# A change to a kernel

A Trainium2 kernel in raw Bass. Each change is traced through the code before it is run; then its result is given, and at the end why.

## The inputs

From the reference program:

~~~python
D_MODEL = 1024
BATCH = 1
SEQ = 512
DEPTH = 2
DEC_BATCH = 8
DEC_SEQ = 1
PAST_LEN = 2048
PAGE_SIZE = 128
N_A = DEPTH // 2
N_B = DEPTH - N_A
MIX_W = D_MODEL
MEM_W = D_MODEL // 4
TOK_W = MIX_W - MEM_W
H_A = 6
DH_A = TOK_W // H_A
H_B = 6
DV_B = TOK_W // H_B
DQK_B = DV_B // 2
H_M = 4
DH_M = MEM_W // H_M
N_MEM = 256
CHUNK = 128
Q_BLOCK = 128
N_GROUPS = 4
EXP_PER_GROUP = 4
N_EXPERTS = N_GROUPS * EXP_PER_GROUP
TOP_K_IN_GROUP = 2
D_EXPERT = D_MODEL // 4
ALPHA = (2.0 * DEPTH) ** 0.25
BETA = (8.0 * DEPTH) ** -0.25
LN_EPS = 1e-5
F32 = jnp.float32
A_SPLITS = (TOK_W, TOK_W, TOK_W, TOK_W, H_A, H_A, MEM_W)
B_SPLITS = (2 * H_B * DQK_B, MEM_W)
KV_SPLITS = (2 * H_B * DQK_B, H_B * DV_B)
A_IN = sum(A_SPLITS)
B_IN = sum(B_SPLITS)
KV_W = sum(KV_SPLITS)
kernel_name = 'yoco_mlstm_diffattn_hmoe_step'
~~~

The reference program's inputs, by name, type and shape:

~~~text
x_prompt: float32 [1, 512, 1024]
x_sample: float32 [8, 1, 1024]
mem_prompt: float32 [1, 256, 1024]
cache_mem_k: float32 [2, 8, 256, 4, 64]
cache_mem_v: float32 [2, 8, 256, 4, 64]
state_mlstm_C: float32 [1, 8, 6, 128, 128]
state_mlstm_n: float32 [1, 8, 6, 128]
state_mlstm_m: float32 [1, 8, 6]
cache_k: float32 [160, 128, 2, 6, 64]
cache_v: float32 [160, 128, 6, 128]
page_table: int32 [8, 16]
w_in_a: float32 [1, 1024, 3340]
b_igate: float32 [1, 6]
b_fgate: float32 [1, 6]
w_in_b: float32 [1, 1024, 1024]
lambda_qk: float32 [1, 4, 64]
subln_g: float32 [1, 128]
w_kv_shared: float32 [1024, 1536]
w_mem_kv: float32 [2, 1024, 512]
w_out: float32 [2, 1024, 1024]
ln_mix_g: float32 [2, 1024]
ln_mix_b: float32 [2, 1024]
ln_ffn_g: float32 [2, 1024]
ln_ffn_b: float32 [2, 1024]
w_group: float32 [2, 1024, 4]
b_group: float32 [2, 4]
w_router: float32 [2, 1024, 16]
b_router: float32 [2, 16]
w_e1: float32 [2, 16, 1024, 256]
w_e3: float32 [2, 16, 1024, 256]
w_e2: float32 [2, 16, 256, 1024]
~~~

## The kernel

This version passes the check below. Parts that the changes do not touch are left out, as marked.

~~~python
from contextlib import ExitStack
import numpy as np
import concourse.bass as bass
import concourse.mybir as mybir
F32 = mybir.dt.float32
I32 = mybir.dt.int32
U32 = mybir.dt.uint32
ALU = mybir.AluOpType
ACT = mybir.ActivationFunctionType
AX = mybir.AxisListType
P = 128
D = 1024
KC = D // P
SEQ = 512
NB = 8
TOK = SEQ + NB
HALF = TOK // 2
PT = SEQ // P
NT = PT + 1
H = 6
HM = 4
DM = 64
NMEM = 256
MT = NMEM // P
# ... lines 25 to 95 left out
        self.sem, self.n = sem, 0
# ... lines 97 to 100 left out
def build(nc, I, O, stop=None):
    ctx = ExitStack()
    with ctx:
        def sb(name, shape, dt=F32, c=ctx):
            return c.enter_context(nc.sbuf_tensor(name, shape, dt))
        def sem(name):
            return ctx.enter_context(nc.semaphore(name))
# ... lines 108 to 118 left out
        MEMV = sb("MEMV", [P, 2, MT, NMEM])
# ... lines 120 to 126 left out
        def at(name, offset, shape, dt=F32):
# ... lines 128 to 132 left out
        PB = [ctx.enter_context(nc.psum_tensor(f"bank{i}", [P, 512], F32)) for i in range(8)]
# ... lines 134 to 142 left out
        def store(eng, dst, src):
            stores[0] += 1
            eng.dma_start(dst, src).then_inc(out_done, 16)
# ... lines 146 to 158 left out
        def natural_unit(slab_n, t, outs, by, col=0, width=512, src=XT):
# ... lines 160 to 209 left out
        MKN = cat_all[:, H * TOK:H * TOK + 4 * NMEM].rearrange("p (l t n) -> p l t n", l=2, t=MT)[:, 0]
# ... lines 211 to 234 left out
        def feature_pair(n, c, dst, banks):
            return [dict(slab=n, m=P, w=HALF, by=("act", "dve")[i], bank=banks[i],
                         lhsT=lambda w, k: w[:, k, c * P:(c + 1) * P],
                         rhs=lambda w, k, i=i: XT[:, k, i * HALF:(i + 1) * HALF],
                         outs=[(lambda b: b[:, 0:HALF], dst[:, i * HALF:(i + 1) * HALF], ACT.Copy)]) for i in range(2)]
# ... lines 240 to 242 left out
        def row_units(n, by, outs, banks):
            return [dict(slab=n, m=P, w=256, by=by, bank=banks[t],
                         lhsT=lambda w, k, t=t: XT[:, k, t * P:(t + 1) * P], rhs=lambda w, k: w[:, k, :],
                         outs=[outs(t)]) for t in range(PT)]
# ... lines 247 to 251 left out
        def sample_unit(n, dsts, func, bank):
            return [dict(slab=n, m=NB, w=256, by="act", bank=bank, quarters=True,
                         lhsT=lambda w, k: XT[:, k, SEQ:TOK], rhs=lambda w, k: w[:, k, :],
                         outs=quarter_outs(256, dsts, [func] * 4))]
# ... lines 256 to 259 left out
        def mem_units(c, banks):
            dst = (MKN, MEMV[:, 0, :, :])[c]
            return [dict(slab=W_MEM[c], m=P, w=256, by=("act", "dve")[t], bank=banks[t],
                         lhsT=lambda w, k, t=t: MEMT[:, k, t * P:(t + 1) * P], rhs=lambda w, k: w[:, k, :],
                         outs=[(lambda b: b[:, 0:256], dst[:, t, :], ACT.Copy)]) for t in range(MT)]
# ... lines 265 to 297 left out
        with nc.Block() as block:
            @block.sync
            def _(sp):
# ... lines 301 to 309 left out
                def state_back(h):
                    sp.wait_ge(cb_new, h + 1)
                    sp.dma_start(O["C_s"][:, :, h, :].rearrange("b p d -> p b d"), CB[:, h % 2, :, :]).then_inc(state_out[h % 2], 16)
# ... lines 313 to 368 left out
                sp.dma_start(O["mem_k"][0].rearrange("(t p) d -> p t d", p=P), MKN).then_inc(keys_kept, 16)
# ... lines 370 to 383 left out
                                    last = nc.tensor.matmul(PB[u["bank"]][32 * j:32 * j + H, 0:HALF], WG[:, k, H * (j // 2):H * (j // 2) + H],
                                                            XT[:, k, (j % 2) * HALF:(j % 2 + 1) * HALF], start=(k == 0), stop=(k == KC - 1))
# ... lines 386 to 393 left out
                                    last = nc.tensor.matmul(PB[u["bank"]][32 * j:32 * j + NB, 0:64], u["lhsT"](w, k), u["rhs"](w, k)[:, j * 64:(j + 1) * 64],
                                                            start=(k == 0), stop=(k == KC - 1))
                                continue
                            last = nc.tensor.matmul(PB[u["bank"]][:, 0:u["w"]], u["lhsT"](w, k), u["rhs"](w, k),
                                                    start=(k == 0), stop=(k == KC - 1))
# ... lines 399 to 474 left out
            def _(act):
# ... lines 476 to 505 left out
                for h in range(H):
# ... lines 507 to 514 left out
                    nc.scalar.activation(CN[:, h, :], PB[7][:, 0:P + 1], ACT.Copy, scale=QSCALE).then_inc(cn_out, 1)
# ... lines 516 to 522 left out
                    nc.scalar.activation(CAT[:, h, 0:SEQ], PB[6][:, :], ACT.Copy).then_inc(tokt_out, 1)
                act.wait_ge(mk_done, 1)
                nc.scalar.activation(MEMKT[:, 0, :, :].rearrange("p a n -> p (a n)"), PB[4][:, :], ACT.Copy).then_inc(mk_evac, 1)
            @block.vector
            def _(dve):
# ... lines 528 to 535 left out
                                last = nc.vector.tensor_copy(dst, cut(PB[u["bank"]]))
# ... lines 537 to 557 left out
                ttt(SR[:, 1, :], IG[:, SEQ:TOK], SLM[:, 1, :], ALU.subtract).then_inc(gates_c, 1)
# ... lines 559 to 648 left out
        def memory_attention(l):
            with ExitStack() as st:
# ... lines 651 to 665 left out
                with nc.Block() as block:
                    @block.sync
                    def _(sp):
# ... lines 669 to 671 left out
                        if l == 0:
                            sp.wait_ge(cb_new, H)
                            sp.dma_start(O["C_s"][:, :, H - 1, :].rearrange("b p d -> p b d"), CB[:, (H - 1) % 2, :, :]).then_inc(state_out[(H - 1) % 2], 16)
# ... lines 675 to 683 left out
                    def _(pe):
                        def scores(hh):
                            if hh >= 2:
                                pe.wait_ge(ms_exp, b4 + hh - 1)
                            for t in range(PT):
                                last = nc.tensor.matmul(score_bank(hh, t), MQ[head_rows(hh), hh // 2, t * P:(t + 1) * P],
                                                        MEMKT[head_rows(hh), l, hh // 2, :], start=True, stop=True)
                            last.then_inc(ms_ready, 1)
# ... lines 692 to 703 left out
                        for hh in range(HM):
# ... lines 705 to 712 left out
                            if hh + 2 < HM:
                                scores(hh + 2)
# ... lines 715 to 719 left out
                            for m in range(MT):
                                last = nc.tensor.matmul(PB[6 + hh % 2][head_rows(hh), :], MEMV[:, l, m, hh * DM:(hh + 1) * DM],
# ... lines 722 to 744 left out
                    def _(act):
# ... lines 746 to 752 left out
                        for hh in range(HM):
# ... lines 754 to 756 left out
                            nc.scalar.activation(PMT[:, hh % 2, 1, :], PB[5][:, :], ACT.Copy).then_inc(mt_out, 1)
# ... lines 758 to 760 left out
                            nc.scalar.activation(CAT[head_rows(hh), H + hh // 2, 0:SEQ], PB[6 + hh % 2][head_rows(hh), :],
                                                 ACT.Copy).then_inc(mo_out, 1)
# ... lines 763 to 767 left out
                    def _(dve):
# ... lines 769 to 771 left out
                        for hh in range(HM):
                            last = nc.vector.tensor_copy(QM[head_rows(hh), hh // 2, :, hh], MQ[head_rows(hh), hh // 2, SEQ:TOK])
# ... lines 774 to 784 left out
                        def sample_heads():
# ... lines 786 to 796 left out
                            ttt(CAT[:, 0:H, SEQ:TOK], acc, rden, ALU.mult).then_inc(smp_done, 1)
# ... lines 798 to 841 left out
        kv_out = sem("kv_out")
# ... lines 843 to 864 left out
        def transpose_tile(nc, pe, t, n, turns=2):
            r = rows(t)
            pe.wait_ge(xn_ready, n + 1)
            if n >= turns:
                pe.wait_ge(xt_out, n + 1 - turns)
            for k in range(KC):
                last = nc.tensor.transpose(PB[4 + 2 * (n % turns) + k // 4][:, (k % 4) * P:(k % 4) * P + r],
                                           X[0:r, t, k * P:(k + 1) * P], const("ident", 0, r, 0, r))
            last.then_inc(xt_ready, 1)
        def transposed_out(nc, act, t, n, turns=2):
            r = rows(t)
            act.wait_ge(xt_ready, n + 1)
            for c in range(2):
                last = nc.scalar.activation(XT[:, 4 * c:4 * c + 4, t * P:t * P + r],
                                            PB[4 + 2 * (n % turns) + c][:, :].rearrange("p (k n) -> p k n", k=4)[:, :, 0:r], ACT.Copy)
# ... lines 880 to 885 left out
        W13 = at("W13", 0, [P, WRING, KC, 512])
# ... lines 887 to 892 left out
        XGT = xt_flat[:, 0:2 * D].rearrange("p (u k n) -> p u k n", u=2, k=KC)
# ... lines 894 to 909 left out
        WM1 = at("WM1", 4 * 16384, [P, 2, KC, 256])
        MEMT1 = at("MEMT1", 114688, [P, KC, NMEM])
        MKN1 = xt_flat[:, 3 * D:3 * D + 512].rearrange("p (t n) -> p t n", t=MT)
        def output_and_norm(l):
            with ExitStack() as st:
                GB = at(f"GBM{l}", 122880, [P, 2, D])
                LNS = at(f"LNSM{l}", 131072, [P, 2, 20])
                LT = at(f"LT{l}", 131232, [20, TOK])
# ... lines 918 to 922 left out
                with nc.Block() as block:
# ... lines 924 to 939 left out
                    def _(pe):
                        pe.wait_ge(wout_in, 32 * (l + 1))
                        for i in range(NT + 1):
                            if i < NT:
# ... lines 944 to 946 left out
                                for c in range(2):
                                    for k in range(KC):
                                        if t < PT:
                                            last = nc.tensor.matmul(PB[2 * (i % 2) + c][:, :], CAT[:, k, t * P:(t + 1) * P],
                                                                    w_out(c)[:, k, :], start=(k == 0), stop=(k == KC - 1))
                                            continue
                                        for j in range(4):
                                            last = nc.tensor.matmul(PB[2 * (i % 2) + c][32 * j:32 * j + NB, 0:P], CAT[:, k, SEQ:TOK],
                                                                    w_out(c)[:, k, j * P:(j + 1) * P], start=(k == 0), stop=(k == KC - 1))
# ... lines 956 to 958 left out
                        def logits(t):
                            out, at = (PB[2], t * P if t < PT else 3 * P) if t != PT - 1 else (PB[3], 0)
                            for k in range(KC):
                                last = nc.tensor.matmul(out[0:20, at:at + rows(t)], WR[:, l, k, :], XT[:, k, t * P:t * P + rows(t)],
                                                        start=(k == 0), stop=(k == KC - 1))
# ... lines 964 to 981 left out
                    def _(act):
                        for i, t in enumerate(ORDER):
                            deviation_step(nc, act, t, n0 + i, LNS)
                            if i == NT - 1:
                                act.wait_ge(lgt_ready, 2 * l + 1)
                                nc.scalar.activation(LT[:, 0:(PT - 1) * P], PB[2][0:20, 0:(PT - 1) * P], ACT.Copy)
                                nc.scalar.activation(LT[:, SEQ:TOK], PB[2][0:20, 3 * P:3 * P + NB], ACT.Copy).then_inc(lgt_out, 1)
# ... lines 989 to 991 left out
                        nc.scalar.activation(LT[:, (PT - 1) * P:SEQ], PB[3][0:20, 0:P], ACT.Copy).then_inc(lgt_out, 1)
                    @block.vector
                    def _(dve):
# ... lines 995 to 998 left out
                        for i, t in enumerate(ORDER):
                            dve.wait_ge(mm_ready, m0 + i + 1)
                            r = rows(t)
                            for c in range(2):
                                if t < PT:
                                    last = nc.vector.scalar_tensor_tensor(X[:, t, 512 * c:512 * c + 512], X[:, t, 512 * c:512 * c + 512],
                                                                          ALPHA, PB[2 * (i % 2) + c][:, :], ALU.mult, ALU.add)
                                    continue
# ... lines 1007 to 1016 left out
        XN = nc.dram_tensor("XN", (TOK, D), F32, kind="Internal").ap()
# ... lines 1018 to 1021 left out
        def route(l, R):
# ... lines 1023 to 1027 left out
            def on_sp(sp):
                if l == 0:
                    sp.wait_ge(mem1_out, 4)
                    sp.dma_start(O["mem_k"][1].rearrange("(t p) d -> p t d", p=P), MKN1).then_inc(mem1_kept, 16)
                    sp.dma_start(O["mem_v"][1].rearrange("(t p) d -> p t d", p=P), MEMV[:, 1, :, :]).then_inc(mem1_kept, 16)
            MEM1_BANKS = (0, 1, 5, 0)
            def on_pe(pe):
                def memory(n):
# ... lines 1036 to 1038 left out
                    for k in range(KC):
                        last = nc.tensor.matmul(PB[MEM1_BANKS[n]][:, 0:256], MEMT1[:, k, t * P:(t + 1) * P], WM1[:, c, k, :],
                                                start=(k == 0), stop=(k == KC - 1))
# ... lines 1042 to 1054 left out
                nc.tensor.matmul(PB[3][:, 0:NT * NE], const("before"), MS[:, 2, :, :].rearrange("p t e -> p (t e)"),
                                 start=True, stop=False)
# ... lines 1057 to 1075 left out
            def on_act(act):
                if l == 0:
                    for n in range(4):
                        c, t = divmod(n, MT)
                        act.wait_ge(mem1_ready, n + 1)
                        nc.scalar.activation((MKN1, MEMV[:, 1, :, :])[c][:, t, :], PB[MEM1_BANKS[n]][:, 0:256], ACT.Copy).then_inc(mem1_out, 1)
                if l == 0:
                    act.wait_ge(mem1_ready, 5)
                    nc.scalar.activation(MEMKT[:, 1, :, :].rearrange("p a n -> p (a n)"), PB[1][:, :], ACT.Copy).then_inc(mem1_out, 1)
# ... lines 1085 to 1243 left out
            return dict(sp=on_sp, pe=on_pe, act=on_act, weights_act=weights_on_act, pool=on_pool, dve=on_dve)
        def experts(l, R):
# ... lines 1246 to 1267 left out
            def on_pe(pe):
                def turn(g):
# ... lines 1270 to 1274 left out
                    for k in range(KC):
                        last = nc.tensor.transpose(PB[k // 4][:, (k % 4) * P:(k % 4 + 1) * P], XG[:, g % 3, k * P:(k + 1) * P], ident)
                    last.then_inc(xgt_ready, 1)
                def hidden(g):
# ... lines 1279 to 1285 left out
                    for k in range(KC):
                        for j in range(4):
                            last = nc.tensor.matmul(PB[2 + g % 2][32 * j:32 * j + 32, :], XGT[:, g % 2, k, 32 * j:32 * j + 32],
                                                    W13[:, LANES[l][g][j] % WRING, k, :],
                                                    start=(k == 0), stop=(k == KC - 1))
# ... lines 1291 to 1330 left out
            def on_act(act, between):
                def turned(g):
# ... lines 1333 to 1335 left out
                    nc.scalar.activation(XGT[:, g % 2, 0:4, :].rearrange("p k n -> p (k n)"), PB[0][:, :], ACT.Copy).then_inc(xgt_out, 1)
                def down(g):
# ... lines 1338 to 1342 left out
                    nc.scalar.activation(YB[g % 2][:, 0:512], PB[5][:, :], ACT.Copy).then_inc(y_out, 1)
# ... lines 1344 to 1384 left out
            return dict(sp=on_sp, pe=on_pe, act=on_act, dve=on_dve)
        def extra_tiles(l, R):
# ... lines 1387 to 1409 left out
            def on_pe(pe):
                def body(k, n):
                    pe.wait_ge(ov_hot, n + 1)
                    for c in range(KC):
# ... lines 1414 to 1419 left out
                    for c in range(KC):
                        last = nc.tensor.matmul(PB[2][0:OVR, :], XOT[:, c, :], W13[:, 0, c, :], start=(c == 0), stop=(c == KC - 1))
# ... lines 1422 to 1436 left out
            def on_act(act):
                def body(k, n):
                    act.wait_ge(ov_t, n + 1)
                    nc.scalar.activation(XOT[:, 0:4, :], PB[0][:, :].rearrange("p (k n) -> p k n", k=4)[:, :, 0:OVR], ACT.Copy).then_inc(ov_tc, 1)
# ... lines 1441 to 1443 left out
                    nc.scalar.activation(YO[:, 0:512], PB[5][0:OVR, :], ACT.Copy).then_inc(ov_yc, 1)
# ... lines 1445 to 1451 left out
                nc.scalar.activation(R["SW2"][0:1, 3, 0:1], R["SW2"][0:1, 3, 0:1], ACT.Copy).then_inc(y_all, 1)
# ... lines 1453 to 1474 left out
            return dict(sp=on_sp, pe=on_pe, act=on_act, dve=on_dve)
        ys_in = [sem(f"ys_in{t}") for t in range(NT)]
        sum_done, y_weighed = sem("sum_done"), sem("y_weighed")
        def combination(l, R):
# ... lines 1479 to 1494 left out
            def on_act(act, behind=None):
                def weigh(i):
# ... lines 1497 to 1499 left out
                    nc.scalar.activation(YG[0:r, i, 0, :], YG[0:r, i, 0, :], ACT.Copy, scale=WT2[0:r, 0, t:t + 1]).then_inc(y_weighed, 1)
# ... lines 1501 to 1561 left out
            return dict(sp=on_sp, pool=on_pool, act=on_act, dve=on_dve, first=n0)
        def feed_forward(l):
# ... lines 1564 to 1568 left out
            R = dict(LG=t("LG", [P, NT, 20]), GHV=t("GHV", [P, NT, 4]), T4=t("T4", [P, 2, NT, 4]), O5=t("O5", [P, 2, NT * 20]), M5=t("M5", [P, 2, NT * 5]),
# ... lines 1570 to 1590 left out
            return dict(sp=on_sp, pe=on_pe, act=on_act, pool=first["pool"], dve=on_dve), extra_tiles(l, R), combination(l, R)
# ... lines 1592 to 1610 left out
        WV = at("WV", 81920, [P, 3, KC, 256])
        Q12 = at("Q12", 81920, [P, H, TOK])
        K12 = at("K12", 94400, [P, H, TOK])
        VN = at("VN", 106880, [P, NT, TOKW])
        QD = at("QD", 122240, [P, H, NB, 32])
        KNEW = at("KNEW", 128384, [P, H, NB])
# ... lines 1617 to 1631 left out
        WT = at("WT", 73728, [P, 2, PT, P])
        PMT = at("PMT", 73728, [P, MT, SEQ])
        OMD = at("OMD", 77824, [P, TOKW])
        PPO = at("PPO", 80896, [P, 2, P])
        PSM = at("PSM", 122240, [P, 2, NMEM])
        PST = at("PST", 124288, [P, 2, MT * P])
# ... lines 1638 to 1651 stand in the diff
                return natural_unit(7 + c, t, [(lambda b: b[:, 0:256], VN[:, t, c * 256:(c + 1) * 256], ACT.Copy)], "act", width=256)
            return natural_unit(7 + c, PT, quarter_outs(256, [VN[0:NB, PT, c * 256 + j * 64:c * 256 + (j + 1) * 64] for j in range(4)], [ACT.Copy] * 4), "act", width=256)
        Q_AT = [(0, 1), (2, 1), (3, 1)]
        for c in range(3):
            units.append(dict(slab=c, place=Q_AT[c], m=NB, w=256, by="act", quarters=True,
                              lhsT=lambda w, k: XT[:, k, SEQ:TOK], rhs=lambda w, k: w[:, k, :],
                              outs=quarter_outs(256, [QSN[:, (c + 3 * (j // 2)) * P + 64 * (j % 2):(c + 3 * (j // 2)) * P + 64 * (j % 2) + 64] for j in range(4)], [ACT.Copy] * 4)))
        units += [value_unit(PT, c) for c in range(3)]
        TURNED = len(units)
        units.append(dict(by="dve", outs=[(lambda b, f=f, q=q: b[DM * q:DM * q + DM, NB * f:NB * f + NB],
                                           QD[DM * q:DM * q + DM, f, :, 2 * f + q], ACT.Copy) for f in range(H) for q in range(2)]))
# ... lines 1663 to 1665 left out
        units += feature_units(4, (1, 1), K12) + feature_units(5, (2, 2), K12) + feature_units(6, (3, 2), K12)
        K_ALL = len(units)
        units += feature_units(0, (0, 1), Q12)
        EARLY = len(units)
        units += feature_units(1, (1, 2), Q12)
        PAIR1 = len(units)
        units += feature_units(2, (0, 2), Q12)
# ... lines 1673 to 1677 left out
        for i, u in enumerate(units):
            u["bank"] = i % 4 if i < EARLY else 3
        follows = {U0 + 3: (1, 1), EARLY - 1: (2, 0), PAIR1 - 1: (3, 1)}
        act_by = lambda n: base_act + sum(u["by"] == "act" for u in units[:n])
        dve_by = lambda n: base_dve + sum(u["by"] == "dve" for u in units[:n])
        turns = [(2 * s + (j in (1, 2, 5, 6)), (3, 0, 3, 0, 2, 1, 2, 1)[j]) for s in range(3) for j in range(8)]
# ... lines 1684 to 1688 left out
        for n in range(len(turns)):
            items.append(("weights", n))
            for step in ("values", None):
                if (step is None) < late.get(n, 0):
# ... lines 1693 to 1703 left out
        stream = [("k", g, p, half) for g in range(2) for p in range(PAGES) for half in range(2)]
# ... lines 1705 to 1717 left out
        before, now, at_stream, at_softmax, last_at = [], 0.0, 0, 0, 0.0
        landing = [5.0, 5.0, 11.0, 15.0]
        own_at = {}
        def spread(n):
            turn, half = divmod(5 * n // 4, 2)
            return items.index((("weights", "values")[half], turn))
        for kind, n in items:
            mine = []
            while at_stream < len(stream):
# ... lines 1727 to 1735 left out
                else:
# ... lines 1737 to 1744 left out
                    due = max(landing[load] if load is not None else 0.0, last_at + lags.get(piece[0], 0.0))
# ... lines 1746 to 1749 left out
                    if load is not None and piece[-1 if piece[0] == "k" else 0] in (1, "v"):
# ... lines 1751 to 1758 left out
        for i in range(V0):
            units[i]["after"] = on_bank.get(units[i]["bank"])
            on_bank[units[i]["bank"]] = ("unit", i)
        for k, (kind, n) in enumerate(items):
            for piece in before[k]:
                if piece[0] in ("own", "pt"):
                    piece_after[piece] = on_bank.get(3)
                    on_bank[3] = piece
            if kind == "post" and n < POSTS:
                piece_after[kind, n] = on_bank.get(3)
                on_bank[3] = (kind, n)
            if kind in ("tile", "unit"):
                units[n]["after"] = on_bank.get(units[n]["bank"])
                on_bank[units[n]["bank"]] = ("unit", n)
        plan = []
        for (kind, n), mine in zip(items + [("end", 0)], before):
            for piece in mine:
                load = load_of(piece)
                if load is not None and piece[-1 if piece[0] == "k" else 0] in (1, "v") and load + 4 < NLOAD:
                    plan.append(("page", load + 4))
            if kind == "unit":
                plan += [("half", n)] if n in follows else []
        plan.append(("out", 0))
        lam_in, lam_sum, lam_exp, qd_ready, vnew_ready = (sem(n) for n in ("lam_in", "lam_sum", "lam_exp", "qd_ready", "vnew_ready"))
# ... lines 1783 to 1785 left out
        for n in range(NLOAD):
            row = list(page_count[-1])
            row[n % 4] += 16 if n >= 4 * PAGES else 64
            page_count.append(row)
        own_out = sem("own_out")
        own_full, sc_out, pg_max, px_ready = (sem(n) for n in ("own_full", "sc_out", "pg_max", "px_ready"))
        ds_ready, dm_ready, de_ready, dw_ready, dt_ready, dt_out, do_ready, do_out = (
            sem(n) for n in ("ds_ready", "dm_ready", "de_ready", "dw_ready", "dt_ready", "dt_out", "do_ready", "do_out"))
        pt_ready, pt_out, po_ready, po_diag, pf_ready, pf_out = (sem(n) for n in ("pt_ready", "pt_out", "po_ready", "po_diag", "pf_ready", "pf_out"))
        sq_ready, sq_sum, sq_sd, cf_done = (sem(n) for n in ("sq_ready", "sq_sum", "sq_sd", "cf_done"))
        eps_ready, rms_sd, on_ready, ot_ready, ot_out = (sem(n) for n in ("eps_ready", "rms_sd", "on_ready", "ot_ready", "ot_out"))
        def page_slot(n):
            return PGS[:, n % 4, :]
        def place_free(n):
            return page_used, n + 1
        def score_bank(hh, t):
            return PB[2 * (hh % 2) + t // 2][:, (t % 2) * NMEM:(t % 2 + 1) * NMEM]
        def head_rows(hh):
            return slice(DM * (hh % 2), DM * (hh % 2) + DM)
# ... lines 1805 to 1811 stand in the diff
                experts0["sp"](sp)
                for n in range(4):
                    if n % 2 == 0:
                        sp.wait_ge(h_done, LAST[0][13 + n // 2] + 1)
                    sp.dma_start(half_place((0, 4, 1, 2)[n], n), half_slab((0, 4, 1, 2)[n])).then_inc(half_in[n], 16)
                extra0["sp"](sp)
# ... lines 1818 to 1838 left out
                for n in range(4):
                    if n == 2:
                        for slab, slot in ((5, 2), (6, 3)):
                            sp.wait_ge(proj_done, units[slot - 1]["n"] + 1)
                            sp.dma_start(half_place(slab, slot), half_slab(slab)).then_inc(half_in[slot], 16)
                    load(n)
                for what, n in plan:
                    if what == "page":
                        load(n)
                    elif what == "half":
                        slab, slot = follows[n]
                        sp.wait_ge(proj_done, units[n]["n"] + 1)
                        sp.dma_start(half_place(slab, slot), half_slab(slab)).then_inc(half_in[slot], 16)
# ... lines 1852 to 1854 left out
                        sp.wait_ge(so_ready, 4)
                        for c in range(2):
                            sp.dma_start(WOUT0[:, c, :, :], I["w_out"][1][:, :, c * 512:(c + 1) * 512]).then_inc(wout_in, 16)
            @block.gpsimd
            def _(pool):
                experts0["pool"](pool)
# ... lines 1861 to 1870 stand in the diff
                    pe.wait_ge(page_in[n % 4], page_count[n + 1][n % 4])
                def piece_k(g, p, half):
                    c, q = divmod(p, 4)
                    f, n = 4 * g + c, g * PAGES + p
                    bank = PB[6 + f % 2]
                    if q == 0 and half == 0:
# ... lines 1877 to 1880 left out
                    if half == 0:
                        page_ready(n)
                    page = page_slot(n).rearrange("p (j i n) -> p j i n", j=4, i=H)
                    for i in range(3 * half, 3 * half + 3):
                        for j in range(4):
                            last = nc.tensor.matmul(bank[32 * j:32 * j + 32, q * P:(q + 1) * P],
                                                    QD[:, i, 4 * g + j, :], page[:, j, i, :], start=(i == 0), stop=(i == H - 1))
                    if half == 1:
                        last.then_inc(page_used, 1)
                def bank_free(user):
                    if user is None:
# ... lines 1892 to 1899 left out
                    else:
                        pe.wait_ge(proj_act if units[n]["by"] == "act" else proj_dve, units[n]["emptied"])
                def piece_own(g):
                    bank_free(piece_after["own", g])
                    if g == 0:
                        pe.wait_ge(qd_ready, 1)
                    for i in range(H):
                        for j in range(4):
                            last = nc.tensor.matmul(PB[3][32 * j:32 * j + 32, 0:NB], QD[:, i, 4 * g + j, :], KNEW[:, i, :],
# ... lines 1909 to 1921 left out
                def piece_pt(turn):
# ... lines 1923 to 1926 left out
                    bank = PB[3]
                    if c < 4:
                        for q in range(4):
                            last = nc.tensor.transpose(bank[:, q * P:(q + 1) * P], PP[:, g, 4 * c + q, :], ident)
                    else:
                        last = nc.tensor.transpose(bank[0:NB, 0:P], PN[:, g, :], ident)
# ... lines 1933 to 2003 left out
                def unit(i):
                    u = units[i]
                    bank_free(u["after"])
                    if i == TURNED:
                        pe.wait_ge(proj_act, act_by(3))
                        for f in range(H):
                            last = nc.tensor.transpose(PB[u["bank"]][:, NB * f:NB * f + NB], QSN[:, f * P:(f + 1) * P], const("ident", 0, NB, 0, NB))
                        last.then_inc(proj_done, 1)
                        return
                    if u["slab"] >= 7:
                        pe.wait_ge(wv_in[u["slab"] - 7], 16)
                    else:
                        pe.wait_ge(half_in[u["place"][0]], 16 * u["place"][1])
                    w = WV[:, u["slab"] - 7, :, :] if u["slab"] >= 7 else W2[:, u["place"][0], :, :]
                    for k in range(KC):
                        if u.get("quarters"):
                            n = u["w"] // 4
                            for j in range(4):
# ... lines 2022 to 2042 stand in the diff
                        pe.wait_ge(de_ready, len(turns) - 1 + hh)
                        pe.wait_ge(proj_act, act_by(nu))
                        pe.wait_ge(proj_dve, dve_by(nu))
                    else:
                        pe.wait_ge(mo_out, HM + hh - 1)
                    for t in range(PT):
                        last = nc.tensor.matmul(score_bank(hh, t), MQ[head_rows(hh), hh // 2, t * P:(t + 1) * P],
# ... lines 2050 to 2068 left out
                pe.wait_ge(lam_in, 1)
                nc.tensor.matmul(PB[4][:, 0:2], const("ones", 0, DM), LAM[0:DM, 2:4], start=True, stop=True).then_inc(lam_sum, 1)
                for k, (kind, n) in enumerate(items):
                    if kind == "tile":
                        continue
                    samples(k)
                    if kind == "unit":
                        unit(n)
                        if n == EARLY - 1:
                            scores(0)
                            scores(1)
                    elif kind == "weights":
                        h, i = turns[n]
                        pe.wait_ge(dw_ready, n + 1)
                        if n == 0:
                            pe.wait_ge(lam_exp, 1)
                        if n >= 2:
                            pe.wait_ge(do_out, n - 1)
                        for j in range(i + 1):
                            last = nc.tensor.transpose(PB[4 + n % 2][:, j * P:(j + 1) * P], PW[:, n % 2, 0, j * P:(j + 1) * P], ident)
                        last.then_inc(dt_ready, 1)
                        if n + 2 < len(turns):
                            scores(n + 2)
                    elif kind == "values":
                        h, i = turns[n]
                        pe.wait_ge(dt_out, n + 1)
                        for j in range(i + 1):
                            last = nc.tensor.matmul(PB[4 + n % 2][:, 0:P], WT[:, n % 2, j, :], VN[:, j, h * P:(h + 1) * P],
                                                    start=(j == 0), stop=(j == i))
                        last.then_inc(do_ready, 1)
                        if n == len(turns) - 1:
                            mem_scores(0)
                            mem_scores(1)
                    elif kind == "post":
# ... lines 2103 to 2105 left out
                        else:
                            pe.wait_ge(do_out, len(turns) - 1 + n % 2)
# ... lines 2108 to 2122 left out
                    elif kind == "memv":
                        pe.wait_ge(mt_out, 2 * (HM + n + 1))
                        for m in range(MT):
                            last = nc.tensor.matmul(PB[2 * (n % 2)][head_rows(n), :], MEMV[:, 1, m, n * DM:(n + 1) * DM],
# ... lines 2127 to 2130 left out
            def _(act):
                def fill(f):
                    g, c = (f // 4, f % 4) if f < 8 else (f - 8, 4)
                    if c < 4:
                        act.wait_ge(page_used, g * PAGES + 4 * c + 4)
                        nc.scalar.activation(PP[:, g, 4 * c:4 * c + 4, :].rearrange("p q n -> p (q n)"), PB[6 + f % 2][:, :], ACT.Copy).then_inc(sc_out, 1)
                    else:
                        act.wait_ge(own_full, g + 1)
                        nc.scalar.activation(PN[:, g, :], PB[3][:, 0:NB], ACT.Copy).then_inc(own_out, 1)
# ... lines 2140 to 2161 left out
                def unit(i):
                    u = units[i]
                    if u["by"] == "act":
                        act.wait_ge(proj_done, u["n"] + 1)
                        for cut, dst, func in u["outs"]:
                            last = nc.scalar.activation(dst, cut(PB[u["bank"]]), func)
                        last.then_inc(proj_act, 1)
                def exponentials(n):
                    h, i = turns[n]
                    act.wait_ge(dm_ready, n + 1)
                    for m in range(2):
                        last = nc.scalar.activation(PW[:, n % 2, m, 0:P * (i + 1)], turn_bank(n, m)[:, 0:P * (i + 1)], ACT.Exp,
# ... lines 2174 to 2197 left out
                for k, (kind, n) in enumerate(items):
                    if kind == "tile":
                        continue
# ... lines 2201 to 2205 left out
                    elif kind == "weights":
                        h, i = turns[n]
                        if n + 1 < len(turns):
                            exponentials(n + 1)
                        act.wait_ge(dt_ready, n + 1)
                        nc.scalar.activation(WT[:, n % 2, 0:i + 1, :].rearrange("p j d -> p (j d)"), PB[4 + n % 2][:, 0:P * (i + 1)],
                                             ACT.Copy).then_inc(dt_out, 1)
                    elif kind == "values":
                        h, i = turns[n]
                        act.wait_ge(do_ready, n + 1)
                        nc.scalar.activation(tokens_of(h)[:, i, :], PB[4 + n % 2][:, 0:P], ACT.Copy)
                        nc.scalar.activation(JUNK[:, :], PB[4 + n % 2][:, 0:P], ACT.Square, accum_out=SS[:, 0, h, i:i + 1]).then_inc(do_out, 1)
                        if n in (16, len(turns) - 1):
                            act.wait_ge(eps_ready, 1)
                            act.wait_ge(do_out, n + 1)
                            heads = slice(0, POSTS) if n == 16 else slice(POSTS, H)
                            nc.scalar.activation(SS[:, 1, heads, :], SS[:, 0, heads, :], ACT.Sqrt, scale=1.0 / P, bias=EPSC[:, 0:1]).then_inc(rms_sd, 1)
                        if n == len(turns) - 1:
                            mem_exponentials(0)
                            mem_exponentials(1)
                    elif kind == "post":
                        act.wait_ge(ot_ready, n + 1)
                        nc.scalar.activation(CAT[:, n, 0:SEQ], post_bank(n)[:, :], ACT.Copy, scale=SMALL[:, 10:11]).then_inc(ot_out, 1)
                    elif kind == "mem":
# ... lines 2230 to 2232 left out
                        nc.scalar.activation(PMT[:, 1, :], PB[5][:, :], ACT.Copy).then_inc(mt_out, 1)
                    elif kind == "memv":
                        act.wait_ge(mo_ready, HM + n + 1)
                        nc.scalar.activation(CAT[head_rows(n), H + n // 2, 0:SEQ], PB[2 * (n % 2)][head_rows(n), :], ACT.Copy).then_inc(mo_out, 1)
                samples(len(items))
            @block.vector
            def _(dve):
# ... lines 2240 to 2252 left out
                def samples(k):
                    for kind, *a in before[k]:
# ... lines 2255 to 2306 left out
                        elif kind == "sq":
# ... lines 2308 to 2311 left out
                            link(nc.vector.tensor_scalar(CAT[:, 0:H, SEQ:TOK], OS[:, 0, :, :], SMALL[:, 10:11], 1.0 - LAM_INIT, ALU.mult, ALU.mult))
                def unit(i):
                    u = units[i]
                    if u["by"] == "dve":
                        dve.wait_ge(proj_done, u["n"] + 1)
                        for cut, dst, func in u["outs"]:
                            last = nc.vector.tensor_copy(dst, cut(PB[u["bank"]]))
                        last.then_inc(proj_dve, 1)
                def maxima(n):
                    h, i = turns[n]
                    dve.wait_ge(ds_ready, n + 1)
                    for m in range(2):
                        d = turn_bank(n, m)[:, P * i:P * (i + 1)]
                        last = nc.vector.tensor_tensor(d, d, const("future"), ALU.add)
                    link(last)
                    for m in range(2):
                        last = nc.vector.tensor_reduce(MD[:, n % 2, 2, m:m + 1], turn_bank(n, m)[:, 0:P * (i + 1)], AX.X, ALU.max)
# ... lines 2329 to 2355 left out
                nc.vector.tensor_tensor(LAM[0:DM, 2:3], SMALL[0:DM, 11:12], SMALL[0:DM, 12:13], ALU.mult)
                nc.vector.tensor_tensor(LAM[0:DM, 3:4], SMALL[0:DM, 13:14], SMALL[0:DM, 14:15], ALU.mult).then_inc(lam_in, 1)
# ... lines 2358 to 2365 left out
                link(nc.vector.scalar_tensor_tensor(LAM[:, 1:2], const("map2"), LAM[:, 0:1], const("map1"), ALU.mult, ALU.add))
                for k, (kind, n) in enumerate(items):
                    if kind != "weights":
                        samples(k)
                    if kind == "unit":
                        unit(n)
# ... lines 2372 to 2378 stand in the diff
                            for hh in range(HM):
                                last = nc.vector.tensor_copy(QM[head_rows(hh), hh // 2, :, hh], MQ[head_rows(hh), hh // 2, SEQ:TOK])
                            last.then_inc(qm_ready, 1)
                        if n == EARLY - 1:
                            maxima(0)
                            maxima(1)
                    elif kind == "weights":
                        h, i = turns[n]
# ... lines 2387 to 2393 left out
                        if n + 2 < len(turns):
                            maxima(n + 2)
                    elif kind == "values":
# ... lines 2397 to 2401 left out
                        if n == len(turns) - 1:
# ... lines 2403 to 2422 left out
        with nc.Block() as block:
            @block.sync
            def _(sp):
# ... lines 2426 to 2428 left out
                for i, t in enumerate(ORDER):
                    sp.wait_ge(xn_ready, combine1["first"] + i + 1)
                    store(sp, O["y"][t * P:t * P + rows(t), :], X[0:rows(t), t, :])
# ... lines 2432 to 2450 left out
OUTS = {
    "y": (TOK, D), "k12": (P, H, TOK), "v": (TOK, TOKW),
# ... lines 2453 to 2495 left out
def prepare(nc, inputs, stop=None):
    arrays, I, O = {}, {}, {}
    for name, a in lay_out(inputs).items():
        arrays["in_" + name] = a
        I[name] = nc.dram_tensor("in_" + name, a.shape, mybir.dt.from_np(a.dtype), kind="ExternalInput").ap()
    for name, shape in OUTS.items():
        O[name] = nc.dram_tensor("out_" + name, shape, F32, kind="ExternalOutput").ap()
    build(nc, I, O, stop)
    return arrays
def kernel(**inputs):
# ... lines 2506 to 2512 left out
    k = o["k12"].transpose(2, 1, 0).reshape(TOK, 2, H, DM)
    return tuple(np.ascontiguousarray(a) for a in (
        y[:SEQ].reshape(1, SEQ, D), y[SEQ:].reshape(NB, 1, D),
        o["mem_k"].reshape(2, 1, NMEM, HM, DM), o["mem_v"].reshape(2, 1, NMEM, HM, DM),
# ... lines 2517 to 2519 left out
        k[SEQ:].reshape(NB, 1, 2, H, DM), v[SEQ:].reshape(NB, 1, H, P)))
~~~

## The check

Each version is built for the chip and then run in the instruction-level simulator with its race detector on. The run must end, and the outputs must be finite and agree with the reference within bounds. A version can fail by a data race, a semaphore race, a deadlock, NaN or inf, wrong values, a read of memory that it has not written, or a refusal by the build. The simulator fills memory that was never written with NaN and refuses most reads of bytes that still belong to an earlier tile. The race detector takes semaphore waits and drains, with what follows from them, as order. Queue order serves between TensorE's matmuls and transposes, except in the row-tile case below; on another engine it does not order a compute instruction's write after an earlier compute instruction's read, whatever the distance. It also counts as data races, when nothing orders them, two engines on one PSUM bank and 32-partition quadrant, reads included; two matmuls from different row tiles of one tiling mode into one bank and quadrant; and two Pool instructions in which different Q7 cores both read or both write the same 16 partitions, the cores being counted from each operand's start partition. A wait on an engine's compute instruction covers its earlier compute instructions. Most reads of SBUF or PSUM bytes last written under another tensor's name are refused, padding included.

## Change 1, to the kernel above

~~~diff
--- before.py
+++ after.py
@@ -1638,14 +1638,14 @@
         OM = at("OM", 126336, [P, 2, NMEM])
         QSN = cat_flat[0:NB, 0:TOKW]
         def tokens_of(h):
-            return Q12[:, h // 2 + 3 * (h % 2), 0:SEQ].rearrange("p (i d) -> p i d", i=PT)
+            return Q12[:, h, 0:SEQ].rearrange("p (i d) -> p i d", i=PT)
         PP = CAT[:, :, :].rearrange("p k n -> p (k n)")[:, 0:2 * PAST].rearrange("p (g q n) -> p g q n", g=2, q=PAGES)
         units = []
         def feature_units(n, place, dst):
-            return [dict(slab=n, place=place, m=P, w=HALF, by=("act", "dve")[half],
+            return [dict(slab=n, place=place, m=P, w=HALF, by=("act", "dve")[half], maps=None if n == 3 else j,
                          lhsT=lambda w, k, j=j: w[:, k, j * P:(j + 1) * P],
                          rhs=lambda w, k, half=half: XT[:, k, half * HALF:(half + 1) * HALF],
-                         outs=[(lambda b: b[:, 0:HALF], dst[:, j if n == 3 else 3 * j + n % 4, half * HALF:(half + 1) * HALF], ACT.Copy)])
+                         outs=[(lambda b: b[:, 0:HALF], dst[:, j if n == 3 else 2 * (n % 4) + j, half * HALF:(half + 1) * HALF], ACT.Copy)])
                     for j in range(2) for half in range(2)]
         def value_unit(t, c):
             if t < PT:
@@ -1805,7 +1805,7 @@
         def post_bank(h):
             return PB[3] if h < POSTS else PB[4 + h % 2]
         def turn_bank(n, m):
-            return PB[m] if n % 2 == 0 else PB[2][:, 256 * m:256 * m + 256]
+            return PB[m] if n % 2 == 0 else (PB[2][:, 0:256], PB[5][:, 256:512])[m]
         with nc.Block() as block:
             @block.sync
             def _(sp):
@@ -1861,10 +1861,13 @@
                 combine0["pool"](pool)
                 pool.wait_ge(proj_act, evac["act"])
                 pool.wait_ge(proj_dve, evac["dve"])
-                pool.dma_start(O["k12"], K12[:, :, :]).then_inc(kv_out, 16)
+                for m in range(2):
+                    for b in range(2):
+                        pool.dma_start(O["k12"][DM * b:DM * b + DM, 3 * m:3 * m + 3, :],
+                                       K12[DM * m:DM * m + DM, :, :].rearrange("p (s b) n -> p b s n", b=2)[:, b]).then_inc(kv_out, 16)
                 pool.dma_start(O["v"][0:SEQ, :].rearrange("(t p) d -> p t d", p=P), VN[:, 0:PT, :]).then_inc(kv_out, 16)
                 pool.dma_start(O["v"][SEQ:TOK, :], VN[0:NB, PT, :]).then_inc(kv_out, 16)
-                pool.wait_ge(kv_out, 48)
+                pool.wait_ge(kv_out, 96)
             @block.tensor
             def _(pe):
                 def page_ready(n):
@@ -2022,21 +2025,26 @@
                                 last = nc.tensor.matmul(PB[u["bank"]][32 * j:32 * j + u["m"], 0:n], u["lhsT"](w, k), u["rhs"](w, k)[:, j * n:(j + 1) * n],
                                                         start=(k == 0), stop=(k == KC - 1))
                             continue
+                        if u.get("maps") is not None:
+                            for m in range(2):
+                                at = m * P + u["maps"] * DM
+                                last = nc.tensor.matmul(PB[u["bank"]][DM * m:DM * m + DM, 0:u["w"]], w[:, k, at:at + DM], u["rhs"](w, k),
+                                                        start=(k == 0), stop=(k == KC - 1))
+                            continue
                         last = nc.tensor.matmul(PB[u["bank"]][0:u["m"], 0:u["w"]], u["lhsT"](w, k), u["rhs"](w, k),
                                                 start=(k == 0), stop=(k == KC - 1))
                     last.then_inc(proj_done, 1)
                 def scores(n):
                     h, i = turns[n]
-                    rr = slice(DM * (h % 2), DM * (h % 2) + DM)
                     if n % 8 == 0:
                         pe.wait_ge(proj_act, act_by((EARLY, PAIR1, PAIR2)[n // 8]))
                         pe.wait_ge(proj_dve, dve_by((EARLY, PAIR1, PAIR2)[n // 8]))
                     if n >= 2:
                         pe.wait_ge(de_ready, n - 1)
                     for m in range(2):
-                        f = (m * H + h) // 2
-                        last = nc.tensor.matmul(turn_bank(n, m)[:, 0:P * (i + 1)], Q12[rr, f, P * i:P * (i + 1)],
-                                                K12[rr, f, 0:P * (i + 1)], start=True, stop=True)
+                        rr = slice(DM * m, DM * m + DM)
+                        last = nc.tensor.matmul(turn_bank(n, m)[:, 0:P * (i + 1)], Q12[rr, h, P * i:P * (i + 1)],
+                                                K12[rr, h, 0:P * (i + 1)], start=True, stop=True)
                     last.then_inc(ds_ready, 1)
                 def mem_scores(hh):
                     if hh < 2:
@@ -2372,7 +2380,11 @@
                         if n == K_ALL - 1:
                             dve.wait_ge(proj_act, act_by(K_ALL))
                             dve.wait_ge(proj_dve, dve_by(K_ALL))
-                            nc.vector.tensor_copy(KNEW[:, :, :], K12[:, :, SEQ:TOK]).then_inc(qd_ready, 1)
+                            for m in range(2):
+                                for b in range(2):
+                                    last = nc.vector.tensor_copy(KNEW[DM * b:DM * b + DM, 3 * m:3 * m + 3, :],
+                                                                 K12[DM * m:DM * m + DM, :, SEQ:TOK].rearrange("p (s b) n -> p b s n", b=2)[:, b])
+                            last.then_inc(qd_ready, 1)
                         if n == nu - 1:
                             dve.wait_ge(proj_act, act_by(nu))
                             dve.wait_ge(proj_dve, dve_by(nu))
~~~

### Trace

1. The hunks in order.
 - `tokens_of` indexes Q12 by `h`. `feature_units` gains `maps` and sends slab n, part j to slot `2 * (n % 4) + j` of Q12 or K12.
 - `turn_bank` for odd turns becomes `(PB[2][:, 0:256], PB[5][:, 256:512])[m]`; even turns keep PB[0] and PB[1].
 - The k12 store becomes four DMAs, and the kv_out wait goes from 48 to 96.
 - The unit loop on TensorE gains a `maps` branch with two matmuls per k, on output partitions 0-63 and 64-127.
 - `scores` takes rows `DM * m` and slot `h`.
 - KNEW is filled by four copies, with qd_ready on the last.

2. Layout of the feature slots. Slab 5 with j=1 has n % 4 = 1, so the slot is 3. The branch reads weight columns `m * P + u["maps"] * DM`, which is 64..127 for m=0 and 192..255 for m=1. Previously columns 0..127 went to slot n % 4 (map 0, heads 2 and 3) and columns 128..255 to slot 3 + n % 4 (map 1). Columns 64..127 are thus map 0 of head 3, and columns 192..255 are map 1 of head 3. Slot 3 now holds head 3, map 0 on rows 0-63 and map 1 on rows 64-127. `scores` reads `Q12[rr, h, ...]` with rr = 64m, which agrees. Slab 3 keeps `maps=None` and slot j, as before.

3. Do the two matmuls per k disturb each other's accumulation? They share bank `u["bank"]`, both contract over all 128 partitions, and they differ in column tile. The Trainium skill's PSUM page makes the zero region of a first matmul the bank times the quadrants written. Partitions 0-63 are quadrants 0 and 1, and 64-127 are 2 and 3, so the second `start` at k=0 leaves the first group's bits alone. The row tile is the same for both, so no row-tile collision arises. Evacuation reads `b[:, 0:HALF]` after proj_done, which the second matmul of k=7 increments.

4. KNEW and the k12 output. The old form is f = 3m + h//2 with rows 64·(h % 2). The copy for m=1, b=0 takes K12 rows 64..127, slots 0, 2, 4, and writes KNEW rows 0..63, slots 3, 4, 5. That is map 1 of heads 0, 2, 4, exactly the old place. All four pairs (m, b) cover 128 rows by six slots. Each copy has one SBUF input, so the two-input quadrant rule does not bite. The destinations are disjoint. The DMAs use the same mapping; four plus two for v make 6 × 16 = 96, matching the new wait.

5. `tokens_of(h)[:, i, :]` overwrites Q12 slot h, columns 128i..128i+127. The only score turn reading that block is turn (h, i) itself, and the write follows do_ready of that turn. Both maps were read by then, through ds_ready, the maxima and the exponentials. No later turn repeats the pair (h, i), so nothing still needed is lost.

6. Is the odd-turn split needed, and is PB[5] free? The two score matmuls now sit in different row tiles (rows 0-63 and 64-127), so one shared bank would collide; separate banks avoid that. But PB[5] has other users for odd n: the transposes `PB[4 + n % 2][:, j * P:(j + 1) * P]`, the WT copy on ScalarE, and the values `PB[4 + n % 2][:, 0:P]`. Odd turns have i in 0, 0, 1, 1, so those use columns 0..255 at most and the scores use 256..511. The columns are disjoint. The conflict rule, however, counts bank and quadrant.

7. Turn 1 by hand. On TensorE, "weights" 1 waits `dw_ready` 2, transposes into `PB[5][:, 0:128]`, increments dt_ready to 2, and at once runs `scores(3)`. Its wait is `pe.wait_ge(de_ready, n - 1)`, that is 2. Turn 3 has h=0+0, i=0, so m=1 writes `PB[5][:, 256:384]` on all 128 partitions.
 On ScalarE, "weights" 1 runs `exponentials(2)`, then `act.wait_ge(dt_ready, 2)`, then reads `PB[4 + n % 2][:, 0:P * (i + 1)]`, which is PB[5], and increments dt_out.

8. Does anything order that copy against the scores(3) matmul? The de_ready wait of 2 needs only the exponentials of turns 0 and 1, if the increment is one per turn, as `pe.wait_ge(de_ready, len(turns) - 1 + hh)` indicates; the increment itself is left out. Even if it also covered later exponentials, the copy stands behind them on the queue. TensorE waits `dt_out` only in "values" 1, after scores(3) was issued. In the other direction, the copy waits for dt_ready, which the transpose increments before scores(3), so it does not wait for scores(3). The pair is unordered: TensorE writes and ScalarE reads bank 5, same quadrants. The old odd turns wrote only PB[2], which no transpose touches.

9. A second pair of the same kind. VectorE in "weights" 1 runs `maxima(3)`, which after ds_ready 4 adds `future` into `turn_bank(3, 1)`, PB[5]. TensorE in "values" 1 waits only `dt_out` 2 and writes `PB[5][:, 0:P]`. Nothing printed orders them either. Turns 3, 5 and so on repeat both patterns. Even turns use PB[0], PB[1] and PB[4], which stay separate.

10. Weighing. The relabelling of heads and maps, the KNEW copies, the stores and the count of 96 are all consistent, so wrong values would not come from them. The odd scores' second map shares PB[5] with the same parity's transposed weights and values. The first unordered pair is the scores(3) matmul against the ScalarE WT copy of turn 1, which no wait separates on any schedule. The forecast is a data race in the form of a PSUM bank conflict.

Verdict before the run: it fails with a data race (chance of passing: 4 in 100).

### Result

The version failed with a data race.

~~~text
PsumBankConflict: PSUM bank conflict (core 0): Activation READ(bank5) and the earlier PE WRITE(bank5) both use PSUM bank 5, partitions 0-31, and nothing orders them: the earlier instruction is PE instruction #3346 and engine Activation is only synchronized with PE instructions through #3344.
Prior Instruction I-9304 :  PE Matmult out=[dt.float32@bank5_set+256:[[512, 128], [1, 128]]] in=[dt.float32@K12_2719_set+199680:[[3120, 64], [1, 128]], dt.float32@Q12_2718_set+199680:[[3120, 64], [1, 128]]] start_tensor_calc=True stop_tensor_calc=True tile_size=(64, 128) tile_position=(64, 0)  update:S[ds_ready]++1
Current Instruction I-10590 : ACT Activation wait:S[dt_ready]>=2 out=[dt.float32@WT_2738_set+512:[[1024, 128], [1, 128]]] in=[dt.float32@bank5_set:[[512, 128], [1, 128]], 0, 1, 0] func=ActivationFunctionType.Copy  update:S[dt_out]++1
~~~

## Trying a fix

Steps 7 and 8 found this fault. Activation I-10590 is turn 1's WT copy, reading bank5; I-9304 is scores(3), m=1, writing bank5 from column 256. PE is known only through #3344, before #3346. Bank 5 must return to weights and values; both maps then share bank 2, requiring a wait between row tiles.

~~~diff
--- before.py
+++ after.py
@@ -1789,4 +1789,5 @@
             page_count.append(row)
         own_out = sem("own_out")
+        first_map = sem("first_map")
         own_full, sc_out, pg_max, px_ready = (sem(n) for n in ("own_full", "sc_out", "pg_max", "px_ready"))
         ds_ready, dm_ready, de_ready, dw_ready, dt_ready, dt_out, do_ready, do_out = (
@@ -1806,5 +1807,5 @@
             return PB[3] if h < POSTS else PB[4 + h % 2]
         def turn_bank(n, m):
-            return PB[m] if n % 2 == 0 else (PB[2][:, 0:256], PB[5][:, 256:512])[m]
+            return PB[m] if n % 2 == 0 else PB[2][:, 256 * m:256 * m + 256]
         with nc.Block() as block:
             @block.sync
@@ -2044,6 +2045,10 @@
                     for m in range(2):
                         rr = slice(DM * m, DM * m + DM)
+                        if n % 2 == 1 and m == 1:
+                            pe.wait_ge(first_map, n // 2 + 1)
                         last = nc.tensor.matmul(turn_bank(n, m)[:, 0:P * (i + 1)], Q12[rr, h, P * i:P * (i + 1)],
                                                 K12[rr, h, 0:P * (i + 1)], start=True, stop=True)
+                        if n % 2 == 1 and m == 0:
+                            last.then_inc(first_map, 1)
                     last.then_inc(ds_ready, 1)
                 def mem_scores(hh):
~~~

Bank 5 loses its score writes, which also ends step 9's pair. In bank 2 the row-64 matmul waits for the row-0 one; turn 1 counts 1, turn 3 counts 2, and turn 23 counts 12. The de_ready wait likely separates successive odd turns. The second start clears bits, not data, and the columns are disjoint. Remaining risks are the unprinted semaphore total and a fault hidden in the relabelled copies or stores; both look small. Chance of passing: 87 in 100.

The patched version passed the check.

The run confirms the cure: odd scores have left bank 5, and `first_map` orders bank 2's two row tiles; it was not run on a chip. It gives up any overlap of the maps in odd turns; even turns keep PB[0] and PB[1]. "Bank 5 must return" is false if read as the only way: waits that order every pair of engines on that bank could instead guard it. They would have to cover the WT copy through `dt_out`, step 9's pair, and ScalarE's reads of the values against `maxima`; this was not tried. That `de_ready` separates successive odd turns in bank 2 rests on left-out lines, and the passed check agrees with it. The relabelling passed only together with these lines.

## Why change 1 failed

The deciding rule is the PSUM page's: two engines may not access one bank and quadrant at once, even at disjoint columns, and the checker asks for an order between them. Before the change, the odd turns' scores stayed in PB[2], away from the transposed weights and values in `PB[4 + n % 2]`. Both maps of a turn also used the same `rr`, hence one row tile, so sharing PB[2] needed no wait.

A chip would be harmed by an overlap: the PSUM page measured TensorE writes against ScalarE reads as an error with wrong data. This kernel was not run on a chip.

The trace in hindsight. Steps 7 and 8 decided it.

Step 8 is false in "PB[2], which no transpose touches": TURNED is 3 + 3 = 6, its bank is 6 % 4 = 2, and that unit transposes QSN into it. The transposes that put weights into PB[4] and PB[5] do avoid PB[2], so the finding stands.

Step 8's reading of de_ready as one per turn leaned on left-out lines, as that step says, and its finding does not depend on it. Step 9's second pair depends on the item order, partly left out, since a later "values" 1 could follow a wait on newer VectorE work; the message does not settle it. The patched version does not have that pair, since its scores leave PB[5].

To carry over. When an operand is moved to another PSUM bank to separate row tiles, list every other user of that bank across the software pipeline, and check that each pair on different engines that touches the same quadrant is ordered, even where their columns are disjoint.
